# A change to a kernel

A Trainium2 kernel in raw Bass. Each change is traced through the code before it is run; then its result is given, and at the end why.

## The inputs

From the reference program:

~~~python
D_MODEL = 1024
BATCH = 1
SEQ = 2048
DEPTH = 1
DEC_BATCH = 8
DEC_SEQ = 8
PAST_LEN = 4096
PAGE_SIZE = 128
N_MIXERS = 4
W_GRP = D_MODEL // N_MIXERS
D_IN = 9 * W_GRP
LRU_HEADS = 4
LRU_HD = W_GRP // LRU_HEADS
LRU_CONV = 4
LRU_C = 8.0
SCONV_W = 3
S5_CH = 16
S5_GROUPS = W_GRP // S5_CH
S5_STATE = 64
ATT_HEADS = 4
HEAD_DIM = W_GRP // ATT_HEADS
PATTERNS = ((128, 1), (512, 4), (2048, 16))
MAX_WINDOW = 2048
Q_BLK = 128
REL_BUCKETS = 32
REL_MAX_DIST = 2048
N_GROUPS = 4
EXP_PER_GROUP = 8
N_EXPERTS = N_GROUPS * EXP_PER_GROUP
TOP_K = 2
D_EXPERT = 512
MOE_BLK = 128
EPS = 1e-6
NEG = -1e30
kernel_name = 'hybrid_parallel_groups_decode_step'
~~~

The reference program's inputs, by name, type and shape:

~~~text
x_prompt: float32 [1, 2048, 1024]
x_sample: float32 [8, 8, 1024]
c_prompt: float32 [1, 1024]
c_sample: float32 [8, 1024]
state_lru_h: float32 [1, 8, 256]
state_lru_conv: float32 [1, 8, 3, 256]
state_sconv: float32 [1, 8, 2, 256]
state_s5_re: float32 [1, 8, 16, 64]
state_s5_im: float32 [1, 8, 16, 64]
cache_win_k: float32 [1, 8, 2048, 4, 64]
cache_win_v: float32 [1, 8, 2048, 4, 64]
rel_bias: float32 [32, 4]
mod_w: float32 [1, 1024, 6144]
mod_b: float32 [1, 6144]
norm_mix: float32 [1, 1024]
norm_ffn: float32 [1, 1024]
w_in: float32 [1, 1024, 2304]
lru_conv_w: float32 [1, 4, 256]
lru_conv_b: float32 [1, 256]
lru_wa: float32 [1, 4, 64, 64]
lru_ba: float32 [1, 256]
lru_wx: float32 [1, 4, 64, 64]
lru_bx: float32 [1, 256]
lru_lambda: float32 [1, 256]
sconv_w: float32 [1, 3, 256]
s5_log_dt: float32 [1, 16]
s5_a_re: float32 [1, 16, 64]
s5_a_im: float32 [1, 16, 64]
s5_b_re: float32 [1, 16, 64, 16]
s5_b_im: float32 [1, 16, 64, 16]
s5_c_re: float32 [1, 16, 16, 64]
s5_c_im: float32 [1, 16, 16, 64]
s5_d: float32 [1, 256]
s5_glu_w: float32 [1, 256, 512]
s5_glu_b: float32 [1, 512]
q_norm: float32 [1, 64]
k_norm: float32 [1, 64]
out_norm: float32 [1, 1024]
w_out: float32 [1, 1024, 1024]
router_g_w: float32 [1, 1024, 4]
router_g_b: float32 [1, 4]
router_e_w: float32 [1, 1024, 32]
router_e_b: float32 [1, 32]
moe_w_gate: float32 [1, 32, 1024, 512]
moe_w_up: float32 [1, 32, 1024, 512]
moe_w_down: float32 [1, 32, 512, 1024]
~~~

## The kernel

This version passes the check below. Parts that the changes do not touch are left out, as marked.

~~~python
from contextlib import ExitStack
import numpy as np
import concourse.bass as bass
from concourse import mybir
F32 = mybir.dt.float32
I32 = mybir.dt.int32
ALU = mybir.AluOpType
ACT = mybir.ActivationFunctionType
AX = mybir.AxisListType
P = 128
D = 1024
KT = D // P
TP = 2048
NB, NS = 8, 8
T = TP + NB * NS
W = 256
NT = -(-T // P)
# ... lines 18 to 23 left out
GH = 8
# ... lines 25 to 37 left out
L2 = 640
L3 = 2064
GRP, EPG, NE = 4, 8, 32
MOEB = 256
NBLK = (2 * T + NE * (MOEB - 1)) // MOEB
# ... lines 43 to 48 stand in the diff
DE = 512
FIRST = ["c_silu", "glu_done", "glu_gelu", "glu_y", "h_ready", "hs_ready", "ld_modw0", "ld_modw1",
         "ld_modw2", "ld_modw3", "ld_qkvw", "ld_s5", "ld_vec", "ld_gatew", "ld_wz0", "ld_wz1", "ld_wz2",
         "ld_x0", "ld_x1", "ld_x2", "ld_x3", "ld_x4", "lru_par", "lru_y", "lru_w", "lru_h", "lru_g", "mixer_done", "modT_mm",
         "modT_ready", "mod_mm", "mod_row", "mx_free0", "mx_free1", "mx_free2", "mx_free3", "mx_free4", "mx_full", "norm1_mm",
# ... lines 54 to 56 left out
SECOND = ["att_exp", "att_max", "att_o", "att_pT", "att_ptA", "att_ptV", "att_pv", "att_s", "comb_done", "dest_ready", "gu_mm",
          "h2T_mm", "h2T_ready", "h2_ready", "h2_stored", "hT_mm", "hT_ready", "h_ready2", "lg_free", "lg_mm", "mrg_d",
          "mrg_e", "mrg_o", "mrg_sqrt", "mrg_ss", "odT_mm", "odT_ready", "prj_free", "prj_mm", "qb_ready",
          "route_const", "route_done", "rt_e", "rt_mm", "rt_oh", "rt_x", "silu", "smp_exp", "smp_max", "smp_o", "smp_pT",
          "smp_pt", "smp_pv", "smp_s", "tok_copied", "w_loads", "x1_ready", "x1_sqrt", "x1_ss", "x1_var", "xT_mm", "xtA", "xtV",
          "yA", "yV", "y_mm", "tab_mm", "tab_done",
# ... lines 63 to 71 left out
def build(nc, A, O):
    with ExitStack() as ctx:
        sems = {}
        def S(name):
            name = AGAIN.get(name, name)
            if name not in sems:
                sems[name] = ctx.enter_context(nc.semaphore(name))
            return sems[name]
        def linker(eng, name):
            count = [0]
            def link(ins):
                count[0] += 1
                ins.then_inc(S(name), 1)
                eng.wait_ge(S(name), count[0])
# ... lines 86 to 88 left out
        def take(n, at=None):
            if at is None:
                at = top[0]
                top[0] += n
            assert at + n <= 53200, (at, n)
            return arena[:, at:at + n]
        bank = [ctx.enter_context(nc.psum_tensor(f"bank{i}", [P, 512], F32)) for i in range(8)]
# ... lines 96 to 183 left out
        wg = take(2 * 4096).rearrange("p (s k n) -> p s k n", s=2, k=KT)
        wu = take(2 * 4096).rearrange("p (s k n) -> p s k n", s=2, k=KT)
        wd = take(2 * 4096).rearrange("p (s k n) -> p s k n", s=2, k=4)
        xg = take(2 * 1024).rearrange("p (s d) -> p s d", s=2)
# ... lines 188 to 197 stand in the diff
        bexp = take(NBLK).bitcast(I32)
        used = take(NSUB).bitcast(I32)
        zero_i = take(NPAIR).bitcast(I32)
        rt = [take(NT * 32).rearrange("p (i e) -> p i e", i=NT) for _ in range(6)]
        rs = take(NT * 8 * 3).rearrange("p (n i e) -> p n i e", n=3, i=NT)
# ... lines 203 to 208 left out
        io_i = rs.rearrange("p n i e -> p (n i e)")[:, 0:32].bitcast(I32)
        sub_i = rs.rearrange("p n i e -> p (n i e)")[:, 32:32 + NSUB].bitcast(I32)
# ... lines 211 to 237 left out
        tok_d = dram("tok_d", (NSLOT, 1), I32)
# ... lines 239 to 245 left out
        SCHEDULE += [("row", i) for i in range(NT + 3)]
# ... lines 247 to 287 left out
        def flag(eng, b):
            return eng.value_load(used[0:1, bass.ds(b, 1)], min_val=0, max_val=1)
        def if_used(eng, u, work, signals):
            if u is None:
                work()
                return
            with eng.If(u > 0):
                work()
            with eng.Else():
                for name, before, n in signals:
                    if not (isinstance(before, int) and before == 0):
                        eng.wait_ge(S(name), before)
                    eng.sem_inc(S(name), n)
        def groups(eng, body, signals):
            body(0)
            with eng.Fori(1, LAST) as it:
                if_used(eng, flag(eng, it * 8), lambda: body(it), signals(it))
            if_used(eng, flag(eng, LAST * 8), lambda: body(LAST), signals(LAST))
# ... lines 306 to 316 left out
        def _(sp):
# ... lines 318 to 356 left out
            def bar(step, n):
                if n == 1:
                    for q in range(2):
                        sp.wait_ge(S(f"st_k{q}"), 16 * (9 - q))
                    sp.wait_ge(S("st_qkT"), 16 * NT)
                    sp.wait_ge(S("st_zero_ye"), 16 * 12)
                barrier(sp)(step, n)
            def tab(step):
# ... lines 365 to 381 left out
                for h in range(4):
                    sp.dma_start(t1[:, h, :], bass.AP(tensor=sk1_d.tensor, offset=h * P * L1 + 127, ap=[[L1 - 1, P], [1, 256]])).then_inc(S("ld_t1"), 16)
                    sp.dma_start(t2[:, h, :], bass.AP(tensor=sk2_d.tensor, offset=h * P * L2 + 127, ap=[[L2 - 1, P], [1, 512]])).then_inc(S("ld_t1"), 16)
# ... lines 385 to 447 left out
            def moe(step):
                sp.wait_ge(S("route_done"), 1)
                parts = (("wg", "gu_mm", wg), ("wu", "gu_mm", wu), ("wd", "y_mm", wd))
                def block_(it, s, u):
                    b = it * 8 + 4 * s
                    e = sp.value_load(bexp[0:1, bass.ds(it * 2 + s, 1)], min_val=0, max_val=NE - 1)
                    def work():
                        for name, used_by, w in parts:
                            if not isinstance(it, int) or it > 0:
                                sp.wait_ge(S(used_by), b - 4)
                            sp.dma_start(w[:, s].rearrange("p k n -> p (k n)"),
                                         A[name][bass.ds(e, 1)].rearrange("o p n -> (o p) n")).then_inc(S(f"ld_{name}{s}"), 16)
                    if_used(sp, u, work, [(f"ld_{name}{s}", it * 16, 16) for name, used_by, w in parts])
                def body(it):
# ... lines 462 to 464 left out
            def comb(step):
# ... lines 466 to 478 left out
                for q in range(4):
                    sp.wait_ge(S(f"st_out{q}"), 16 * len(range(q, NT, 4)))
# ... lines 481 to 487 left out
        def _(pool):
# ... lines 489 to 500 left out
            def lru(step, j):
# ... lines 502 to 508 left out
                hh, cc = buf[7 + j], buf[0]
                rows = slice(j * P, j * P + P)
                pool.dma_start(O["p_lru_h"][rows], buf[1][:, TP - 1:TP], allow_slow_non_contiguous=True).then_inc(S("st_mix"), 16)
# ... lines 512 to 555 left out
            def out(step):
                row = {"outA": 0, "outB": 2, "outC": 4}[step[0]]
                pool.wait_ge(S("out_normed"), OUTN[step[0]])
                for j in range(2):
                    pool.dma_start(mix_d[row + j], buf[3 + j][:, 0:T]).then_inc(S("st_mixd"), 16)
# ... lines 561 to 565 left out
            def route(step):
                link(pool.memset(zero_i, 0))
                link(pool.iota(tids, pattern=[[P, NT]], base=0, channel_multiplier=1))
                link(pool.iota(io_i, pattern=[[1, 32]], base=-64, channel_multiplier=0))
                link(pool.iota(sub_i, pattern=[[HB, NSUB]], base=0, channel_multiplier=0))
                link(pool.memset(tri, 1.0))
                link(pool.affine_select(out=tri, in_=tri, compare_op=ALU.is_gt, fill=0.0, base=0, pattern=[[1, P]], channel_multiplier=-1))
                pool.dma_start(tok_d.rearrange("(p b) o -> p (b o)", p=P), zero_i).then_inc(S("st_zero"), 16)
                pool.sem_inc(S("route_const"), 1)
                pool.wait_ge(S("st_zero"), 16)
                pool.wait_ge(S("dest_ready"), 1)
# ... lines 577 to 586 stand in the diff
            def moe(step):
                def pair(it, q):
                    b, s = it * 4 + q, q % 2
                    if not (isinstance(b, int) and b < 2):
                        pool.wait_ge(S("xT_mm"), 2 * b - 2)
                        pool.sem_inc(S("xg_turn"), 1)
                        pool.wait_ge(S(f"ld_xg{s}"), it * 32 + 16 * (q // 2))
                    pool.tensor_copy(tokc[:, s:s + 1], toks[:, bass.ds(b, 1)]).then_inc(S("tok_copied"), 1)
                    pool.wait_ge(S("tok_copied"), b + 1)
                    pool.sem_inc(S("xg_turn"), 1)
                    pool.indirect_dma_start(out=xg[:, s], out_offset=None, in_=h2_d,
                                            in_offset=bass.IndirectOffsetOnAxis(ap=tokc[:, s:s + 1], axis=0)).then_inc(S(f"ld_xg{s}"), 16)
# ... lines 599 to 601 left out
                def body(it):
                    for q in range(4):
                        pair(it, q)
                groups(pool, body, lambda it: [("tok_copied", it * 4, 4)])
            def comb(step):
                for q in range(NT):
# ... lines 608 to 610 left out
                    for k in range(2):
                        pool.indirect_dma_start(out=cy[0:r, q % 4, k], out_offset=None, in_=ye_d,
                                                in_offset=bass.IndirectOffsetOnAxis(ap=dest[0:r, q, k:k + 1], axis=0)).then_inc(S(f"ld_cy{q % 4}"), 16)
# ... lines 614 to 616 left out
        def _(act):
            link = linker(act, "act_own")
            def mod(step):
                act.wait_ge(S("ld_vec"), 16 * 5)
                link(act.activation(cS, cT, ACT.Silu))
# ... lines 622 to 628 left out
            def s5par(step):
# ... lines 630 to 634 left out
                link(act.activation(s5p[:, 13], s5p[:, 4], ACT.Exp, scale=float(CL)))
# ... lines 636 to 708 left out
            def out(step):
                act.wait_ge(S("mixer_done"), ORD[step])
                for j in range(2):
                    link(act.activation(buf[j][:, 0:T], buf[7 + j][:, 0:T], ACT.Square))
                act.sem_inc(S("out_sq"), 1)
                act.wait_ge(S("out_var"), OUTN[step[0]])
                link(act.activation(buf[2][:, 0:T], buf[2][:, 0:T], ACT.Sqrt))
                act.sem_inc(S("out_sqrt"), 1)
# ... lines 717 to 731 left out
                    act.sem_inc(S("qk_sqrt"), 1)
# ... lines 733 to 740 left out
                    act.sem_inc(S("qkT_ready"), 1)
            def bar(step, n):
# ... lines 743 to 745 left out
                if n == 4:
                    for q in range(2):
                        act.wait_ge(S(f"st_ye{q}"), 32 * NSUB // 2)
# ... lines 749 to 789 left out
            def mrg(i):
                r = rows(i)
                if i < NT - 1:
# ... lines 793 to 824 left out
            def route(step):
                act.wait_ge(S("rt_x"), 1)
                link(act.activation(rs[:, 0, :, 0:4], rs[:, 0, :, 0:4], ACT.Exp))
                link(act.activation(rs[:, 1, :, 0], rs[:, 1, :, 0], ACT.Exp))
                act.sem_inc(S("rt_e"), 1)
            def moe(step):
                act.wait_ge(S("route_done"), 1)
                def xt_half(p, s, u):
                    def work():
# ... lines 834 to 873 stand in the diff
                 "row": parts((nrm, 2), (mrg, 0), (logits, 3), (turned, 2)), "route": route, "moe": moe})
        @block.vector
        def _(dve):
            link = linker(dve, "dve_own")
            TT, STT, TS = dve.tensor_tensor, dve.scalar_tensor_tensor, dve.tensor_scalar
            def bc(ap, w):
                return ap.unsqueeze(2).broadcast_to([ap.shape[0], ap.shape[1], w])
            def s5par(step):
                ar, ai, ldt, stp, ex, ang, mag, co, si, abr, abi, zr, zi, m8, t1, t2 = (s5p[:, n] for n in range(16))
                BX, BY, CX, CY = (s5b[:, n] for n in range(4))
# ... lines 884 to 888 left out
                def reduce_angle(dst, shift):
                    link(TS(dst, ang, shift, None, ALU.add))
                    link(TS(mag, dst, float(0.5 / np.pi), 12582912.0, ALU.mult, ALU.add))
                    link(TS(mag, mag, 12582912.0, None, ALU.subtract))
                    link(STT(dst, mag, -6.28125, dst, ALU.mult, ALU.add))
                    link(STT(dst, mag, float(-(2 * np.pi - 6.28125)), dst, ALU.mult, ALU.add))
                    link(TS(dst, dst, 3.1415925, -3.1415925, ALU.min, ALU.max))
                reduce_angle(t1, 0.0)
                reduce_angle(t2, float(np.pi / 2))
                lam = V("lam")
                link(TS(sm[:, 0:2], lam, -1.0, None, ALU.mult))
# ... lines 900 to 903 left out
                link(TS(sm[:, 6:8], y, 2.0, None, ALU.add))
# ... lines 905 to 907 left out
                link(TS(sm[:, 12:14], sm[:, 10:12], 0.0, 1.0 / 17, ALU.mult, ALU.add))
                for q in (15, 13, 11, 9, 7, 5, 3, 1):
                    link(TT(sm[:, 12:14], sm[:, 12:14], sm[:, 10:12], ALU.mult))
                    link(TS(sm[:, 12:14], sm[:, 12:14], 1.0 / q, None, ALU.add))
                link(TT(sm[:, 12:14], sm[:, 12:14], sm[:, 6:8], ALU.mult))
                link(TS(sm[:, 12:14], sm[:, 12:14], 2.0, None, ALU.mult))
                link(STT(sm[:, 12:14], sm[:, 0:2], 0.0, sm[:, 12:14], ALU.max, ALU.add))
                link(TS(sm[:, 8:10], sm[:, 12:14], -4.0, None, ALU.mult))
# ... lines 916 to 922 left out
                link(STT(zr, abr, 1.0, ar, ALU.subtract, ALU.mult))
# ... lines 924 to 1037 left out
            def s5prep(step, j):
                X, Y, CX, CY = (s5b[:, n, GH * j:GH * j + GH] for n in range(4))
                gs = slice(GH * j, GH * j + GH)
# ... lines 1041 to 1068 left out
            def s5(step, j):
                gs = slice(GH * j, GH * j + GH)
# ... lines 1071 to 1136 left out
            def out(step):
                row = {"outA": 0, "outB": 2, "outC": 4}[step[0]]
                for c, (t0, w) in enumerate(CHUNKS):
                    n = base[step] + c
                    dve.wait_ge(S("mx_full"), n + 1)
                    link(TS(buf[2][:, t0:t0 + w], mx(n)[:, 0:w], 1.0 / W, EPS, ALU.mult, ALU.add))
                    dve.sem_inc(S(f"mx_free{n % RB}"), 1)
                dve.sem_inc(S("out_var"), 1)
                dve.wait_ge(S("out_sqrt"), OUTN[step[0]])
                link(dve.reciprocal(buf[2][:, 0:T], buf[2][:, 0:T]))
                for j in range(2):
                    link(STT(buf[3 + j][:, 0:T], buf[7 + j][:, 0:T], V("out_norm", row + j), buf[2][:, 0:T], ALU.mult, ALU.mult))
                dve.sem_inc(S("out_normed"), 1)
                dve.wait_ge(S("st_mixd"), 32 * OUTN[step[0]])
                dve.sem_inc(S("mixer_done"), 1)
# ... lines 1152 to 1172 left out
            def att(step):
# ... lines 1174 to 1196 left out
                def outs(u):
                    if u % 4 == 3:
                        bk = u // 4
                        dve.wait_ge(S("att_pv"), u + 1)
                        link(dve.tensor_copy(ost[:, bk % 2, :, 0:64], bank[4 + bk % 2][:, 0:256].rearrange("p (h c) -> p h c", h=4)))
                        dve.sem_inc(S("att_o"), 1)
# ... lines 1203 to 1309 left out
            def route(step):
                g, e = lg[:, :, 0:4], lg[:, :, 4:36]
                link(dve.memset(hh[HB:P], 0.0))
                link(dve.memset(lg[64:128, NT - 1], 0.0))
# ... lines 1314 to 1316 left out
                it4 = io32[:, 0:4].unsqueeze(1).broadcast_to([P, NT, 4])
                it32 = io32.unsqueeze(1).broadcast_to([P, NT, 32])
                m1, m2, gx = rs[:, 2, :, 0], rs[:, 2, :, 1], rs[:, 0, :, 0:4]
                oh1, oh2, em, t, R, tot = rt
                one4 = rs[:, 2, :, 4:8]
                def first_max(dst, src, mx_, iota, tmp, w):
                    link(dve.tensor_reduce(mx_, src, AX.X, ALU.max))
                    link(TT(tmp, src, bc(mx_, w), ALU.is_equal))
                    link(TT(tmp, tmp, iota, ALU.mult))
                    link(dve.tensor_reduce(rs[:, 2, :, 2], tmp, AX.X, ALU.min))
                    link(TT(dst, iota, bc(rs[:, 2, :, 2], w), ALU.is_equal))
                first_max(one4, g, m1, it4, gx, 4)
                link(TT(gx, g, bc(m1, 4), ALU.subtract))
                link(TS(rs[:, 1, :, 4:8], one4, 1e30, -1e30, ALU.mult, ALU.add))
                for q in range(4):
                    link(TT(em[:, :, 8 * q:8 * q + 8], e[:, :, 8 * q:8 * q + 8], bc(rs[:, 1, :, 4 + q], 8), ALU.add))
                first_max(oh1, em, m1, it32, t, 32)
                link(STT(em, oh1, -2e30, em, ALU.mult, ALU.add))
                first_max(oh2, em, m2, it32, t, 32)
                link(TT(rs[:, 1, :, 0], m2, m1, ALU.subtract))
                dve.sem_inc(S("rt_x"), 1)
                link(dve.memset(oh1[64:128, NT - 1], 0.0))
                link(dve.memset(oh2[64:128, NT - 1], 0.0))
# ... lines 1340 to 1350 left out
                for i in range(NT):
                    link(TT(R[:, i], R[:, i], cnt, ALU.add))
                    link(TT(cnt, cnt, tot[:, i], ALU.add))
                link(TS(pad, cnt, 1.0 / MOEB, (MOEB - 1.0) / MOEB - (MOEB - 1.0) / (2 * MOEB), ALU.mult, ALU.add))
                link(TS(pad, pad, 12582912.0, None, ALU.add))
                link(TS(pad, pad, 12582912.0, float(MOEB), ALU.subtract, ALU.mult))
                link(dve.tensor_tensor_scan(ends, on, pad, 0.0, ALU.mult, ALU.add))
                link(TT(bs, ends, pad, ALU.subtract))
# ... lines 1359 to 1367 stand in the diff
                first = bc(sub4[:, :, 0], 32)
                link(TT(cmpc[0:1], over(ends), first, ALU.is_le))
                link(dve.tensor_reduce(zsum[0:1], cmpc[0:1], AX.X, ALU.add))
                link(TS(zsum[0:1], zsum[0:1], float(NE - 1), None, ALU.min))
                link(dve.tensor_copy(bexp[0:1], zsum[0:1]))
                link(TT(cnt, cnt, bs, ALU.add))
                link(TT(cmpb[0:1], over(bs), first, ALU.is_le))
                link(TT(cmpb[0:1], cmpb[0:1], cmpc[0:1], ALU.subtract))
                link(TT(cmpb[0:1], cmpb[0:1], over(cnt), ALU.mult))
                link(dve.tensor_reduce(zsum[0:1], cmpb[0:1], AX.X, ALU.add))
# ... lines 1378 to 1381 left out
                gp, ex, p1 = rs[:, 2, :, 0], rs[:, 1, :, 0], rs[:, 1, :, 1]
                link(dve.tensor_reduce(gp, gx, AX.X, ALU.add))
                link(dve.reciprocal(gp, gp))
                link(TS(p1, ex, 1.0, None, ALU.add))
                link(dve.reciprocal(p1, p1))
                link(TT(gate[:, :, 0], p1, gp, ALU.mult))
                link(TT(gate[:, :, 1], gate[:, :, 0], ex, ALU.mult))
            def moe(step):
                def xt_half(p, s, u):
                    def work():
# ... lines 1392 to 1434 stand in the diff
                    r = rows(q)
                    g = g2r[0:r, int(q == NT - 1)]
                    dve.wait_ge(S(f"ld_cy{q % 4}"), 32 * (q // 4 + 1))
                    dve.wait_ge(S(f"ld_cx{q % 4}"), 16 * (q // 4 + 1))
                    y1, y2 = cy[0:r, q % 4, 0], cy[0:r, q % 4, 1]
                    link(TS(y1, y1, gate[0:r, q, 0:1], None, ALU.mult))
                    link(STT(y1, y2, gate[0:r, q, 1:2], y1, ALU.mult, ALU.add))
# ... lines 1442 to 1448 left out
        def _(pe):
            mm = pe.matmul
            def mod(step):
                pe.wait_ge(S("ones_ready"), 1)
                pe.wait_ge(S("c_silu"), 1)
                for n in range(12):
# ... lines 1455 to 1458 left out
                    for k in range(KT):
                        mm(o, cS[:, k, :], modw[:, n % 4, k, :], start=(k == 0), stop=False)
                    mm(o, ones[0:1, 0:9], modb[0:1, n * 512:(n + 1) * 512], start=False, stop=True).then_inc(S("mod_mm"), 1)
# ... lines 1462 to 1465 left out
            def norm1(step):
                for c, (t0, w) in enumerate(CHUNKS):
                    if c:
                        pe.wait_ge(S("norm1_var"), c)
                    for k in range(KT):
                        n = c * KT + k
                        pe.wait_ge(S("norm1_sq"), n + 1)
                        mm(bank[0][:, 0:w], ones, sq1[:, n % 2, 0:w], start=(k == 0), stop=(k == KT - 1)).then_inc(S("norm1_mm"), 1)
            def z(step, i):
# ... lines 1475 to 1479 left out
                for c, (t0, w) in enumerate(CHUNKS):
# ... lines 1481 to 1483 left out
                    for k in range(KT):
                        ins = mm(bank[n % 2][:, 0:w], wz[:, i % 3, k, :], hT[:, k, t0:t0 + w], start=(k == 0), stop=(k == KT - 1))
                    ins.then_inc(S("z_mm"), 1)
            def lru(step, j):
                pe.wait_ge(S("lru_y"), j + 1)
                pe.wait_ge(S("ld_gatew"), 16)
                for q in range(2):
                    for c, (t0, w) in enumerate(CHUNKS):
                        n = base[step] + 5 * q + c
                        mx_take(pe, n)
                        mm(mx(n)[:, 0:w], gatew[:, 2 * q + j, :], buf[1][:, t0:t0 + w], start=True, stop=True).then_inc(S("mx_full"), 1)
# ... lines 1495 to 1512 left out
            def s5(step, j):
# ... lines 1514 to 1519 left out
                for g in range(GH):
                    for q, e in enumerate((emat, emat2)):
                        n = b0 + 2 * g + q
                        mx_take(pe, n)
                        mm(mx(n)[:, 0:NC], e[:, g, :], ub[:, g, :], start=True, stop=True).then_inc(S("mx_full"), 1)
                pe.wait_ge(S("s5_g"), j + 1)
                for q in range(4):
                    n = b0 + 16 + q
                    mx_take(pe, n)
                    mm(mx(n), jmat, gg[:, 2 * q:2 * q + 2, :], start=True, stop=True).then_inc(S("mx_full"), 1)
                n = b0 + 20
                mx_take(pe, n)
                mm(mx(n)[:, 0:64], jmat, hb[:, :, NCP:NC], start=True, stop=True).then_inc(S("mx_full"), 1)
                pe.wait_ge(S("s5_h"), j + 1)
                pe.wait_ge(S("toep_ready"), 16 * CL * (j + 1))
                for g in range(GH):
# ... lines 1536 to 1538 left out
                    mm(mx(n)[:, 0:NC], ff[:, g, 1:CL + 1, :], hb[:, g, :], start=False, stop=True).then_inc(S("mx_full"), 1)
# ... lines 1540 to 1550 left out
            def out(step):
                pe.wait_ge(S("out_sq"), OUTN[step[0]])
                for c, (t0, w) in enumerate(CHUNKS):
                    n = base[step] + c
                    mx_take(pe, n)
                    for j in range(2):
                        ins = mm(mx(n)[:, 0:w], ones, buf[j][:, t0:t0 + w], start=(j == 0), stop=(j == 1))
                    ins.then_inc(S("mx_full"), 1)
# ... lines 1559 to 1581 left out
            def tab(step):
                pe.wait_ge(S("ld_tab"), 32)
                for c in range(7):
                    w = min(512, L1 + L2 + L3 - 512 * c)
                    mm(bank[c][0:4, 0:w], rbx[0:33], tabc[0:33, 512 * c:512 * c + w], start=True, stop=True).then_inc(S("tab_mm"), 1)
            def att(step):
# ... lines 1588 to 1590 left out
                def scores(u):
# ... lines 1592 to 1596 left out
                    mm(bank[u % 2][:, 0:128 * len(vt)], qkT[rr, h // 2, q], qkT[rr, 2 + h // 2, k], start=True, stop=True).then_inc(S("att_s"), 1)
                def turn(u):
                    vt = BLOCKS[u // 4][4]
                    pe.wait_ge(S("att_exp"), u + 1)
                    if u >= 2:
                        pe.wait_ge(S("att_ptA" if u % 2 else "att_ptV"), u // 2)
                    for c in range(len(vt)):
                        ins = pe.transpose(bank[2 + u % 2][:, c * P:(c + 1) * P], pp[:, u % 4, c * P:(c + 1) * P], ident)
                    ins.then_inc(S("att_pT"), 1)
# ... lines 1606 to 1623 left out
            def smp(step):
# ... lines 1625 to 1627 left out
                for hf in range(2):
                    for b4 in range(4):
# ... lines 1630 to 1634 left out
                        for c, (c0, w) in enumerate(((0, 512), (512, 512), (1024, 256))):
                            for hp in range(2):
                                mm(bank[c][rr, 0:w], qb[:, b, hp, :], kc[:, b % 2, hp, c0:c0 + w], start=(hp == 0), stop=(hp == 1),
                                   tile_position=(0, 32 * b4))
# ... lines 1639 to 1654 left out
                    for b4 in range(4):
# ... lines 1656 to 1660 left out
                        mm(bank[6][rr, 0:256], spt[0:8, 10, rr], vn[0:8, b], start=False, stop=True,
                           tile_position=(0, 32 * b4)).then_inc(S("smp_pv"), 1)
# ... lines 1663 to 1670 left out
            def prj(i):
# ... lines 1672 to 1675 left out
                for q in range(2):
                    if i:
                        pe.wait_ge(S("prj_free"), 2 * i - 1 + q)
                    for k in range(KT):
                        l = mixl[:, i % 3, k, 0:r] if k < 6 else odt[:, i % 2, k - 6, 0:r]
                        ins = mm(bank[q][0:r], l, wo[:, k, 512 * q:512 * q + 512], start=(k == 0), stop=(k == KT - 1))
# ... lines 1682 to 1692 left out
            def logits(i):
# ... lines 1694 to 1697 left out
                for k in range(KT):
                    mm(bank[5][0:r, 0:36], h2T[:, i % 2, k, 0:r], rw[:, k, :], start=(k == 0), stop=False)
                mm(bank[5][0:r, 0:36], ones[0:1, 0:r], rb[0:1, :], start=False, stop=True).then_inc(S("lg_mm"), 1)
            def route(step):
# ... lines 1702 to 1704 left out
                mm(bank[0][:, :], tri, mf[:, 0:512], start=True, stop=True)
                mm(bank[1][:, 0:32], tri, mf[:, 512:544], start=True, stop=True)
                mm(bank[2][:, :], ones, mf[:, 0:512], start=True, stop=True)
                mm(bank[3][:, 0:32], ones, mf[:, 512:544], start=True, stop=True).then_inc(S("rt_mm"), 1)
            def moe(step):
                pe.wait_ge(S("route_done"), 1)
                def turn(it, m, u):
                    s = m % 2
# ... lines 1713 to 1777 stand in the diff
def _bucket(n):
    n = np.asarray(n).astype(np.int32)
    nf = np.maximum(n, 1).astype(np.float32)
    large = 16 + (np.log(nf / 16) / np.log(2048 / 16) * 16).astype(np.int32)
    return np.where(n < 16, n, np.minimum(large, BK - 1)).astype(np.int32)
def _table_constants():
# ... lines 1784 to 1790 left out
    for d, n in ((d1, near(d1) * 1), (d2, mid(d2) * 1 + far(d2)), (d3, near(d3) * 1 + mid(d3) + far(d3))):
        oh = (np.arange(BK)[:, None] == _bucket(np.clip(d, 0, None))[None]) * (n > 0)
        add = np.where(n > 0, np.log(np.maximum(n, 1)), NEG)
        out.append(np.concatenate([oh, add[None]], axis=0))
    return np.concatenate(out, axis=1).astype(np.float32)
# ... lines 1796 to 1802 left out
def layout(i):
    f = {}
    x = np.concatenate([i["x_prompt"][0], i["x_sample"].reshape(NB * NS, D)], axis=0)
    f["xT"] = x.T.reshape(KT, P, T).transpose(1, 0, 2)
    c = np.concatenate([i["c_prompt"], i["c_sample"]], axis=0)
# ... lines 1808 to 1813 left out
    two = lambda v: np.asarray(v)[0].reshape(-1, 2, P).transpose(2, 1, 0).reshape(P, -1)
    half = lambda v: np.asarray(v)[0].reshape(2, P).T
    vec = [_columns(i["norm_mix"][0]), two(i["lru_conv_w"]), half(i["lru_conv_b"]), half(i["lru_ba"]), half(i["lru_bx"]),
           half(i["lru_lambda"]), two(i["sconv_w"]), half(i["s5_d"]), _columns(i["s5_glu_b"][0]), _columns(i["out_norm"][0]),
# ... lines 1818 to 1821 left out
    f["vec"] = np.concatenate(vec, axis=1)
# ... lines 1823 to 1880 left out
~~~

## The check

Each version is built for the chip and then run in the instruction-level simulator with its race detector on. The run must end, and the outputs must be finite and agree with the reference within bounds. A version can fail by a data race, a semaphore race, a deadlock, NaN or inf, wrong values, a read of memory that it has not written, or a refusal by the build. The simulator fills memory that was never written with NaN and refuses most reads of bytes that still belong to an earlier tile.

## Change 1, to the kernel above

~~~diff
--- before.py
+++ after.py
@@ -43,6 +43,7 @@
 NPAIR = 2 * NBLK
 NSUB = 4 * NBLK
 HB = 64
+HALF = (slice(0, HB), slice(HB, P))
 NSLOT = NBLK * MOEB
 LAST = NBLK // 2 - 1
 assert NBLK % 2 == 0
@@ -188,10 +189,12 @@
         xgT = take(2 * 1024).rearrange("p (s k t) -> p s k t", s=2, k=KT)
         gs = take(512)
         hh = take(512)
-        hhT = take(512).rearrange("p (s k t) -> p s k t", s=2, k=4)
+        hhT = take(1024).rearrange("p (s k t) -> p s k t", s=2, k=4)
         yb = take(2 * 512).rearrange("p (s d) -> p s d", s=2)
         dest = take(NT * 2).bitcast(I32).rearrange("p (i k) -> p i k", k=2)
         gate = take(NT * 2).rearrange("p (i k) -> p i k", k=2)
+        tdst = take(NT * 2).bitcast(I32).rearrange("p (i k) -> p i k", k=2)
+        slot = take(3 * NT * 2).rearrange("p (n i k) -> p n i k", n=3, k=2)
         tids = take(NT).bitcast(I32)
         toks = take(NPAIR).bitcast(I32)
         tokc = take(2).bitcast(I32)
@@ -577,10 +580,10 @@
                 for i in range(NT):
                     r = rows(i)
                     for k in range(2):
-                        pool.indirect_dma_start(out=tok_d, out_offset=bass.IndirectOffsetOnAxis(ap=dest[0:r, i, k:k + 1], axis=0),
+                        pool.indirect_dma_start(out=tok_d, out_offset=bass.IndirectOffsetOnAxis(ap=tdst[0:r, i, k:k + 1], axis=0),
                                                 in_=tids[0:r, i:i + 1], in_offset=None).then_inc(S("st_tok"), 16)
                 pool.wait_ge(S("st_tok"), 16 * 2 * NT)
-                pool.dma_start(toks, tok_d.rearrange("(b p) o -> p (b o)", p=P), allow_slow_non_contiguous=True).then_inc(S("ld_toks"), 16)
+                pool.dma_start(toks, tok_d.rearrange("(p b) o -> p (b o)", p=P)).then_inc(S("ld_toks"), 16)
                 pool.wait_ge(S("ld_toks"), 16)
                 pool.wait_ge(S("h2_stored"), 1)
                 pool.wait_ge(S("route_done"), 1)
@@ -834,40 +837,51 @@
                         act.wait_ge(S("xT_mm"), p * 2 + 2)
                         act.copy(xgT[:, s, 4:8], bank[1][:, :].rearrange("p (k t) -> p k t", k=4)).then_inc(S("xtA"), 1)
                     if_used(act, u, work, [("xtA", p, 1)])
-                def silu(b, n, u):
+                def silu(n, s, u):
+                    b = n * 2 + s
                     def work():
                         act.wait_ge(S("gu_mm"), b + 1)
-                        if not (isinstance(b, int) and b == 0):
-                            act.wait_ge(S("h_ready2"), b)
-                        act.activation(gs[0:HB], bank[2 + n % 2][HB:P, :], ACT.Silu).then_inc(S("silu"), 1)
+                        if not (isinstance(n, int) and n == 0):
+                            act.wait_ge(S("h_ready2"), b - 1)
+                        act.activation(gs[HALF[s]], bank[2 + s][HALF[1 - s], :], ACT.Silu).then_inc(S("silu"), 1)
                     if_used(act, u, work, [("silu", b, 1)])
-                def out(it, q, u):
-                    b, s = it * 8 + q, q % 2
-                    stored = it * 128 + 32 * (q // 2)
+                def out(n, s, u):
+                    b = n * 2 + s
                     def work():
                         act.wait_ge(S("y_mm"), b + 1)
-                        if not (isinstance(b, int) and b < 2):
-                            act.wait_ge(S(f"st_ye{s}"), stored)
+                        if not (isinstance(n, int) and n == 0):
+                            act.wait_ge(S(f"st_ye{s}"), n * 32)
                         act.copy(yb[HB:P, s], bank[4 + s][HB:P, :]).then_inc(S("yA"), 1)
                         act.wait_ge(S("yA"), b + 1)
                         act.dma_start(ye_d[bass.ds(b * HB, HB), 512:1024], yb[HB:P, s]).then_inc(S(f"st_ye{s}"), 16)
                         act.wait_ge(S("yV"), b + 1)
                         act.dma_start(ye_d[bass.ds(b * HB, HB), 0:512], yb[0:HB, s]).then_inc(S(f"st_ye{s}"), 16)
-                    if_used(act, u, work, [("yA", b, 1), (f"st_ye{s}", stored, 32)])
+                    if_used(act, u, work, [("yA", b, 1), (f"st_ye{s}", n * 32, 32)])
+                def unit(n, first, ahead, before):
+                    own, two = (None if first else flag(act, n * 2)), flag(act, n * 2 + 1)
+                    def halves():
+                        silu(n, 0, None)
+                        silu(n, 1, two)
+                    if_used(act, own, halves, [("silu", n * 2, 2)])
+                    if ahead is not None:
+                        xt_half(n + 2, ahead, flag(act, n * 2 + 4))
+                    if before is not None:
+                        outs(n - 1, *before)
+                    return own, two
+                def outs(n, own, two):
+                    def halves():
+                        out(n, 0, None)
+                        out(n, 1, two)
+                    if_used(act, own, halves, [("yA", n * 2, 2), ("st_ye0", n * 32, 32), ("st_ye1", n * 32, 32)])
                 def body(it):
                     last = isinstance(it, int) and it == LAST
-                    for q in range(8):
-                        b = it * 8 + q
-                        if not (last and q == 7):
-                            silu(b + 1, q + 1, flag(act, b + 1))
-                        if q % 2 == 0 and not (last and q == 6):
-                            xt_half(it * 4 + q // 2 + 1, (q // 2 + 1) % 2, flag(act, b + 2))
-                        if q:
-                            out(it, q - 1, flag(act, b - 1))
-                    out(it, 7, flag(act, it * 8 + 7))
+                    before = None
+                    for q in range(4):
+                        before = unit(it * 4 + q, q == 0, None if last and q >= 2 else q % 2, before)
+                    outs(it * 4 + 3, *before)
                 xt_half(0, 0, None)
-                silu(0, 0, None)
-                groups(act, body, lambda it: [("silu", it * 8 + 1, 8), ("xtA", it * 4 + 1, 4), ("yA", it * 8, 8),
+                xt_half(1, 1, flag(act, 2))
+                groups(act, body, lambda it: [("silu", it * 8, 8), ("xtA", it * 4 + 2, 4), ("yA", it * 8, 8),
                                               ("st_ye0", it * 128, 128), ("st_ye1", it * 128, 128)])
             run({"mod": mod, "s5par": s5par, "norm1": norm1, "z": z, "A": lru, "s5": s5, "glu": glu,
                  "outA": out, "outB": out, "outC": out, "qkv": qkv, "bar": bar, "tab": tab, "att": att, "smp": smp,
@@ -1359,9 +1373,15 @@
                 link(TT(R, R, bs.unsqueeze(1).broadcast_to([P, NT, 32]), ALU.add))
                 for k, oh in enumerate((oh1, oh2)):
                     link(TT(t, oh, R, ALU.mult))
-                    link(dve.tensor_reduce(rs[:, 2, :, 2], t, AX.X, ALU.add))
-                    link(dve.tensor_copy(dest[:, :, k], rs[:, 2, :, 2]))
+                    link(dve.tensor_reduce(slot[:, 0, :, k], t, AX.X, ALU.add))
+                flat = slot.rearrange("p n i k -> p n (i k)")
+                link(TS(flat[:, 1], flat[:, 0], 1.0 / P, -(P - 1.0) / (2 * P), ALU.mult, ALU.add))
+                link(TS(flat[:, 1], flat[:, 1], 12582912.0, None, ALU.add))
+                link(TS(flat[:, 1], flat[:, 1], 12582912.0, None, ALU.subtract))
+                link(TS(flat[:, 2], flat[:, 0], float(NPAIR), None, ALU.mult))
+                link(STT(tdst.rearrange("p i k -> p (i k)"), flat[:, 1], 1.0 - P * NPAIR, flat[:, 2], ALU.mult, ALU.add))
                 dve.sem_inc(S("dest_ready"), 1)
+                link(dve.tensor_copy(dest, slot[:, 0]))
                 def over(ap):
                     return ap[0:1].unsqueeze(1).broadcast_to([1, NBLK, 32])
                 sub4 = sub0[0:1].rearrange("p (b q) -> p b q", q=4)
@@ -1392,43 +1412,55 @@
                         dve.wait_ge(S("xT_mm"), p * 2 + 1)
                         dve.tensor_copy(xgT[:, s, 0:4], bank[0][:, :].rearrange("p (k t) -> p k t", k=4)).then_inc(S("xtV"), 1)
                     if_used(dve, u, work, [("xtV", p, 1)])
-                def hidden(b, n, u):
+                def hidden(n, s, u):
+                    b = n * 2 + s
                     def work():
                         dve.wait_ge(S("silu"), b + 1)
-                        if not (isinstance(b, int) and b == 0):
-                            dve.wait_ge(S("hT_mm"), b)
-                        TT(hh[0:HB], gs[0:HB], bank[2 + n % 2][0:HB, :], ALU.mult).then_inc(S("h_ready2"), 1)
+                        if not (isinstance(n, int) and n == 0):
+                            dve.wait_ge(S("hT_mm"), n)
+                        TT(hh[HALF[s]], gs[HALF[s]], bank[2 + s][HALF[s], :], ALU.mult).then_inc(S("h_ready2"), 1)
                     if_used(dve, u, work, [("h_ready2", b, 1)])
-                def hturned(b, n, u):
+                def hturned(n, m, u):
                     def work():
-                        dve.wait_ge(S("hT_mm"), b + 1)
-                        if not (isinstance(b, int) and b < 2):
-                            dve.wait_ge(S("y_mm"), b - 1)
-                        dve.tensor_copy(hhT[:, n % 2], bank[6][:, :].rearrange("p (k t) -> p k t", k=4)[:, :, 0:HB]).then_inc(S("hT_ready"), 1)
-                    if_used(dve, u, work, [("hT_ready", b, 1)])
-                def out(it, q, u):
-                    b, s = it * 8 + q, q % 2
+                        dve.wait_ge(S("hT_mm"), n + 1)
+                        if not (isinstance(n, int) and n < 2):
+                            dve.wait_ge(S("y_mm"), n * 2 - 2)
+                        dve.tensor_copy(hhT[:, m], bank[6][:, :].rearrange("p (k t) -> p k t", k=4)).then_inc(S("hT_ready"), 1)
+                    if_used(dve, u, work, [("hT_ready", n, 1)])
+                def out(n, s, u):
+                    b = n * 2 + s
                     def work():
                         dve.wait_ge(S("y_mm"), b + 1)
-                        if not (isinstance(b, int) and b < 2):
-                            dve.wait_ge(S(f"st_ye{s}"), it * 128 + 32 * (q // 2))
+                        if not (isinstance(n, int) and n == 0):
+                            dve.wait_ge(S(f"st_ye{s}"), n * 32)
                         dve.tensor_copy(yb[0:HB, s], bank[4 + s][0:HB, :]).then_inc(S("yV"), 1)
                     if_used(dve, u, work, [("yV", b, 1)])
+                def outs(n, own, two):
+                    def halves():
+                        out(n, 0, None)
+                        out(n, 1, two)
+                    if_used(dve, own, halves, [("yV", n * 2, 2)])
+                def unit(n, m, first, ahead, before):
+                    own, two = (None if first else flag(dve, n * 2)), flag(dve, n * 2 + 1)
+                    def halves():
+                        hidden(n, 0, None)
+                        hidden(n, 1, two)
+                    if_used(dve, own, halves, [("h_ready2", n * 2, 2)])
+                    if ahead is not None:
+                        xt_half(n + 2, ahead, flag(dve, n * 2 + 4))
+                    if before is not None:
+                        outs(n - 1, *before)
+                    hturned(n, m, own)
+                    return own, two
                 def body(it):
                     last = isinstance(it, int) and it == LAST
-                    for q in range(8):
-                        b = it * 8 + q
-                        hturned(b, q, None if q == 0 else flag(dve, b))
-                        if q % 2 == 0 and not (last and q == 6):
-                            xt_half(it * 4 + q // 2 + 1, (q // 2 + 1) % 2, flag(dve, b + 2))
-                        if not (last and q == 7):
-                            hidden(b + 1, q + 1, flag(dve, b + 1))
-                        if q:
-                            out(it, q - 1, flag(dve, b - 1))
-                    out(it, 7, flag(dve, it * 8 + 7))
+                    before = None
+                    for q in range(4):
+                        before = unit(it * 4 + q, q % 2, q == 0, None if last and q >= 2 else q % 2, before)
+                    outs(it * 4 + 3, *before)
                 xt_half(0, 0, None)
-                hidden(0, 0, None)
-                groups(dve, body, lambda it: [("hT_ready", it * 8, 8), ("xtV", it * 4 + 1, 4), ("h_ready2", it * 8 + 1, 8), ("yV", it * 8, 8)])
+                xt_half(1, 1, flag(dve, 2))
+                groups(dve, body, lambda it: [("h_ready2", it * 8, 8), ("xtV", it * 4 + 2, 4), ("yV", it * 8, 8), ("hT_ready", it * 4, 4)])
             def comb(step):
                 dve.wait_ge(S("ld_g2"), 16 * 9)
                 for q in range(NT):
@@ -1713,65 +1745,83 @@
                     x = xg[:, s].rearrange("p (q k) -> p k q", k=KT)
                     def work():
                         pe.wait_ge(S(f"ld_xg{s}"), it * 32 + 16 * (m // 2) + 16)
+                        if not (isinstance(it, int) and it == 0 and m == 0):
+                            pe.wait_ge(S("xtA"), it * 4 + m)
+                            pe.wait_ge(S("xtV"), it * 4 + m)
                         for h in range(2):
                             for k in range(4):
                                 ins = pe.transpose(bank[h][:, k * P:(k + 1) * P], x[:, 4 * h + k, :], ident)
                             ins.then_inc(S("xT_mm"), 1)
                     if_used(pe, u, work, [("xT_mm", (it * 4 + m) * 2, 2)])
-                def up(it, q, u):
-                    b, n, ws, s = it * 8 + q, q % 2, q // 4, (q // 2) % 2
-                    t = slice(HB * n, HB * n + HB)
+                def up(n, q, s, u):
+                    b, ws, t = n * 2 + s, q // 2, HALF[s]
                     def work():
-                        pe.wait_ge(S("xtA"), it * 4 + q // 2 + 1)
-                        pe.wait_ge(S("xtV"), it * 4 + q // 2 + 1)
-                        for name in ("wg", "wu"):
-                            pe.wait_ge(S(f"ld_{name}{ws}"), it * 16 + 16)
-                        if not (isinstance(b, int) and b < 2):
+                        if not (isinstance(n, int) and n == 0):
                             pe.wait_ge(S("h_ready2"), b - 1)
                         for k in range(KT):
-                            mm(bank[2 + n][HB:P, :], xgT[:, s, k, t], wg[:, ws, k, :], start=(k == 0), stop=(k == KT - 1), tile_position=(0, HB))
-                            ins = mm(bank[2 + n][0:HB, :], xgT[:, s, k, t], wu[:, ws, k, :], start=(k == 0), stop=(k == KT - 1), tile_position=(0, 0))
+                            mm(bank[2 + s][HALF[1 - s], :], xgT[:, q % 2, k, t], wg[:, ws, k, :], start=(k == 0), stop=(k == KT - 1),
+                               tile_position=(0, HB * (1 - s)))
+                            ins = mm(bank[2 + s][HALF[s], :], xgT[:, q % 2, k, t], wu[:, ws, k, :], start=(k == 0), stop=(k == KT - 1),
+                                     tile_position=(0, HB * s))
                         ins.then_inc(S("gu_mm"), 1)
                     if_used(pe, u, work, [("gu_mm", b, 1)])
-                def hturn(b, u):
+                def hturn(n, u):
                     def work():
                         hq = hh.rearrange("p (q k) -> p k q", k=4)
-                        pe.wait_ge(S("h_ready2"), b + 1)
-                        if not (isinstance(b, int) and b == 0):
-                            pe.wait_ge(S("hT_ready"), b)
+                        pe.wait_ge(S("h_ready2"), n * 2 + 2)
+                        if not (isinstance(n, int) and n == 0):
+                            pe.wait_ge(S("hT_ready"), n)
                         for k in range(4):
                             ins = pe.transpose(bank[6][:, k * P:(k + 1) * P], hq[:, k, :], ident)
                         ins.then_inc(S("hT_mm"), 1)
-                    if_used(pe, u, work, [("hT_mm", b, 1)])
-                def down(it, q, u):
-                    b, n, ws = it * 8 + q, q % 2, q // 4
+                    if_used(pe, u, work, [("hT_mm", n, 1)])
+                def down(n, q, s, u):
+                    b, ws = n * 2 + s, q // 2
                     def work():
-                        pe.wait_ge(S("hT_ready"), b + 1)
-                        pe.wait_ge(S(f"ld_wd{ws}"), it * 16 + 16)
-                        if not (isinstance(b, int) and b < 2):
+                        if not (isinstance(n, int) and n == 0):
                             pe.wait_ge(S("yA"), b - 1)
                             pe.wait_ge(S("yV"), b - 1)
                         for k in range(4):
-                            mm(bank[4 + n][0:HB, :], hhT[:, n, k, :], wd[:, ws, k, 0:512], start=(k == 0), stop=(k == 3), tile_position=(0, 0))
-                            ins = mm(bank[4 + n][HB:P, :], hhT[:, n, k, :], wd[:, ws, k, 512:1024], start=(k == 0), stop=(k == 3), tile_position=(0, HB))
+                            mm(bank[4 + s][0:HB, :], hhT[:, q % 2, k, HALF[s]], wd[:, ws, k, 0:512], start=(k == 0), stop=(k == 3),
+                               tile_position=(0, 0))
+                            ins = mm(bank[4 + s][HB:P, :], hhT[:, q % 2, k, HALF[s]], wd[:, ws, k, 512:1024], start=(k == 0), stop=(k == 3),
+                                     tile_position=(0, HB))
                         ins.then_inc(S("y_mm"), 1)
                     if_used(pe, u, work, [("y_mm", b, 1)])
+                def downs(it, q, own, two):
+                    n = it * 4 + q
+                    def halves():
+                        pe.wait_ge(S("hT_ready"), n + 1)
+                        pe.wait_ge(S(f"ld_wd{q // 2}"), it * 16 + 16)
+                        down(n, q, 0, None)
+                        down(n, q, 1, two)
+                    if_used(pe, own, halves, [("y_mm", n * 2, 2)])
+                def unit(it, q, ahead, before):
+                    n = it * 4 + q
+                    own, two = (None if q == 0 else flag(pe, n * 2)), flag(pe, n * 2 + 1)
+                    def halves():
+                        pe.wait_ge(S("xtA"), n + 1)
+                        pe.wait_ge(S("xtV"), n + 1)
+                        for name in ("wg", "wu"):
+                            pe.wait_ge(S(f"ld_{name}{q // 2}"), it * 16 + 16)
+                        up(n, q, 0, None)
+                        up(n, q, 1, two)
+                    if_used(pe, own, halves, [("gu_mm", n * 2, 2)])
+                    if ahead:
+                        turn(*((it, q + 2) if q < 2 else (it + 1, q - 2)), flag(pe, n * 2 + 4))
+                    if before is not None:
+                        downs(it, q - 1, *before)
+                    hturn(n, own)
+                    return own, two
                 def body(it):
                     last = isinstance(it, int) and it == LAST
-                    for q in range(8):
-                        b = it * 8 + q
-                        if not (last and q == 7):
-                            up(*((it, q + 1) if q < 7 else (it + 1, 0)), flag(pe, b + 1))
-                        hturn(b, None if q == 0 else flag(pe, b))
-                        if q % 2 == 0 and not (last and q == 6):
-                            turn(*((it, q // 2 + 1) if q < 6 else (it + 1, 0)), flag(pe, b + 2))
-                        if q:
-                            down(it, q - 1, flag(pe, b - 1))
-                    down(it, 7, flag(pe, it * 8 + 7))
+                    before = None
+                    for q in range(4):
+                        before = unit(it, q, not (last and q >= 2), before)
+                    downs(it, 3, *before)
                 turn(0, 0, None)
-                up(0, 0, None)
-                groups(pe, body, lambda it: [("gu_mm", it * 8 + 1, 8), ("hT_mm", it * 8, 8),
-                                             ("xT_mm", it * 8 + 2, 8), ("y_mm", it * 8, 8)])
+                turn(0, 1, flag(pe, 2))
+                groups(pe, body, lambda it: [("gu_mm", it * 8, 8), ("hT_mm", it * 4, 4), ("xT_mm", it * 8 + 4, 8), ("y_mm", it * 8, 8)])
             run({"mod": mod, "norm1": norm1, "z": z, "A": lru, "s5prep": s5prep, "s5": s5, "glu": glu,
                  "outA": out, "outB": out, "outC": out, "qkv": qkv, "bar": barrier(pe), "tab": tab, "att": att, "smp": smp,
                  "row": parts((prj, 1), (logits, 3), (mrg, 0), (turn_h2, 2)), "route": route, "moe": moe})
~~~

### Trace

1. Hunks in order:
 - HALF names partitions 0:64 and 64:128.
 - hhT doubles; tdst and slot are new.
 - Pool scatters by tdst and reads tok_d as "(p b)".
 - ACT: silu and out are regrouped into units n of two halves s (banks 2-5, gs, yb; sems silu, yA, st_ye). xt_half runs two units ahead.
 - DVE route: slot, tdst, later dest.
 - DVE moe: hidden, hturned, outs per unit (hh, hhT, bank 6).
 - PE: turn gains xtA/xtV waits; up, hturn, downs per unit. hT_mm and hT_ready now count units.

2. Constants. NT = 17, NBLK = (4224 + 8160)//256 = 48, NPAIR = 96, NSUB = 192, LAST = 23. hhT: 1024 = 2*4*128, so t = 128, matching bank[6] as (k=4, t=128). slot: 102 = 3*17*2. Growth is 512 + 34 + 102 = 648 words. The arena base and several takes are left out, so the total against 53200 cannot be formed.

3. Does tdst name the right row? For slot d = 128b + p, the read view puts (p, b) at row 96p + b = 96d + b(1 - 12288). flat[:,1] is d/128 - 127/256, rounded by adding and subtracting 12582912 in separate instructions. A remainder of 0 gives b - 0.496, 127 gives b + 0.496; both round to b. Products stay below 1.18 million, exact in fp32. d = 12287: b = 95, 1179552 - 95*12287 = 12287, the last row. d = 128: 12288 - 12287 = 1. Both agree.

4. Who writes tdst and dest before their reads? The STT into tdst is linked, then `dve.sem_inc(S("dest_ready"), 1)`, and Pool waits on that. dest is copied after that signal, but its printed reader is Pool's comb, behind Pool's `wait_ge(S("route_done"), 1)`. The route_done increment is left out; the printed DVE code continues with linked work after the dest copy. rs[:, 2, :, 2] loses a write with no later printed reader. The zero fill of tok_d already covers all rows in the same view, so padding slots read token 0.

5. Partition legality. s=0: wg to bank[2][64:128] at column 64, wu to [0:64] at column 0. s=1: wg to bank[3][0:64] at column 0, wu to [64:128] at column 64. Each tile position equals its output's start partition. silu s=1 moves bank[3][0:64] to gs[64:128]; hidden s=1 uses gs[64:], hh[64:], bank[3][64:], all starting at 64. The two accumulation groups in a bank lie in different quadrants, which the Trainium skill's PSUM page treats as independent.

6. gs and banks 2/3. For b = 2n+s the previous user is b-2, whose hidden makes h_ready2 = b-1. Both silu and up wait for b-1. n=1, s=0: wait 1; n=1, s=1: wait 2; n=95, s=1: wait 190. That hidden followed its silu through `wait_ge(S("silu"), b + 1)`, so the one wait covers both readers.

7. hh. hidden(n) waits hT_mm >= n, meaning hturn(n-1) finished. hturn(n) waits h_ready2 >= 2n+2, so it needs both halves or the skip count. With `two` clear, hh[64:128] is stale: is it defined? Route's `link(dve.memset(hh[HB:P], 0.0))` covers the first unit, later ones hold finite products. Those columns land in hhT[..., 64:128], which down(n,1) would read, and it is skipped by the same flag.

8. hhT and bank 6. hturned(n) waits hT_mm >= n+1 and y_mm >= 2n-2; down(n-2) is the slot's reader and brings y_mm to 2(n-2)+2 = 2n-2. hturn(n) waits hT_ready >= n, freeing bank 6.

9. xgT with look-ahead two. turn(n+2) follows up(n) on PE, and xt_half(n+2) overwrites the slot up(n) reads. ACT issues it after silu(n,*), which waited gu_mm up to 2n+2; DVE after hidden(n,*), which waited on silu. The PE page further gives matmuls completing in program order. If own is clear, up(n) read nothing, and up(n-2) was waited for two units earlier. Banks 0/1: the old gate sat in up; turn(p) now waits xtA >= p and xtV >= p, i.e. xt_half(p-1). For p=1 it is 1; p=2 needs 2, both from the preamble.

10. xg. Pool's pair b waits xT_mm >= 2b-2, turn(b-2) done. Turn(it+1, 1) waits ld_xg1 >= (it+1)*32+16, the first pair on that slot in group it+1. Its flag is sub 2 of the group's first block, so Pool has entered that group too.

11. Are the flags monotone enough for own=None and nesting? A pair of subs lies in one block of four; within a block sub 2q+1 used implies 2q used. Groups enter on flag it*8, so q=0 is used. Look-ahead index n*2+4 reaches at most 23*8+6 = 190 < 192 for the last group.

12. Counters at a skipped group: gu_mm 8it (+8), hT_mm 4it (+4), xT_mm 2(4it+2) = 8it+4 (+8), y_mm 8it; ACT silu 8it, xtA 4it+2, yA 8it, st_ye 128it; DVE alike. it=1: 12 for xT_mm, from six turns. At LAST xtA overshoots by two only when skipped, with no reader afterwards.

13. Removed waits: up's xtA, xtV, ld_wg and ld_wu waits move into halves; down's hT_ready and ld_wd waits into downs. sp reloads at gu_mm or y_mm >= 8it+4s-4, exactly the four subs of the old block. Weight slot q//2 matches.

14. Banks 4/5 and yb. down waits yA, yV >= b-1. out waits st_ye{s} >= 32n, two stores of 16 per prior unit. ACT cannot store the low half before yV >= b+1. The final total 32*96 matches bar's 32*NSUB//2.

15. Deadlock walk, unit n. PE: up(n), turn(n+2), downs(n-1), hturn(n). ACT: silu(n), xt_half(n+2), outs(n-1). DVE: hidden(n), xt_half(n+2), outs(n-1), hturned(n). turn(n+2) needs xt_half(n+1), from the previous unit; downs(n-1) needs hturned(n-1), previous unit; outs(n-1) needs downs(n-1), ahead of hturn(n). At group end PE's downs(3) needs hturned(3), which DVE does before its outs(3). No cycle. Live flags per engine are about five, and fewer loads occur than before; the register limit is not stated by the Trainium skill.

16. Weighing. No fault was met. The riskiest new access is overwriting xgT slot q%2 two units ahead; ACT's `act.wait_ge(S("gu_mm"), b + 1)` before it closes it. What stays open is the arena total, through left-out takes. The forecast is that the version passes.

Verdict before the run: it passes the check (chance of passing: 85 in 100).

### Result

The version passed the check. It also gave the right result on a Trainium2 chip.

## Why change 1 passed

A near version failed with a data race:

~~~text
PsumBankConflict: PSUM bank conflict (core 0): PE WRITE(bank0) and the earlier DVE READ(bank0) both use PSUM bank 0, partitions 0-31, and nothing orders them: the earlier instruction is DVE instruction #1722 and engine PE is only synchronized with DVE instructions through #1715.
Prior Instruction I-10108 : DVE TensorCopy wait:S[qk_sqrt]>=1 out=[dt.float32@arena_set+28889:[[53200, 128], [1, 512]]] in=[dt.float32@bank0_set:[[512, 128], [1, 512]]]  update:S[qkT_ready]++1
[cut]
~~~

From that version to this one:

~~~diff
--- before.py
+++ after.py
@@ -1746,4 +1746,7 @@
                     def work():
                         pe.wait_ge(S(f"ld_xg{s}"), it * 32 + 16 * (m // 2) + 16)
+                        if not (isinstance(it, int) and it == 0 and m == 0):
+                            pe.wait_ge(S("xtA"), it * 4 + m)
+                            pe.wait_ge(S("xtV"), it * 4 + m)
                         for h in range(2):
                             for k in range(4):
~~~

The easiest place to break is PSUM banks 0 and 1. `turn(0, 0, None)` and `turn(0, 1, flag(pe, 2))` now run one after the other on PE, and both write these banks. The old order put `up` between two turns, and its waits on `xtA` and `xtV` also drained the banks. Those waits now sit in the unit's `halves`, after both preamble turns. In this version `turn` waits `S("xtA")` and `S("xtV")` for `it * 4 + m`. That is 1 for the second turn and 2 for the third, so the previous unit's copies have finished.

The near version lacks exactly these waits. Its message reports a PE write to bank0 after a DVE read that nothing orders. The message does not name the PE instruction, so it is likely the second turn's transposes. The DVE copy waits for 1, increments by 1 and moves 512 words from bank0, which fits `xt_half(0, 0, None)`. Its printed names `qk_sqrt` and `qkT_ready` are likely reused semaphores through `AGAIN.get(name, name)`; that table is left out.

The message gives the deciding rule: a PE write must be ordered behind another engine's read of the same bank and quadrant. The Trainium skill's PSUM page agrees per bank and quadrant, and calls an overlap a hardware error. The near version on a chip is not run.

The trace in hindsight. The forecast was right. Step 9 decided it: "the old gate sat in up; turn(p) now waits xtA >= p and xtV >= p", with 1 and 2 for the next two turns. The near version's race is the absence of that wait. Step 16 named the xgT slot as the riskiest access, while the near run failed on bank 0. The pass settles the arena total that steps 2 and 16 left open, and the register doubt of step 15. Step 4 leaned on the left-out increment of `route_done`, and step 15's "about five" live flags was an estimate.

To carry over. When a change issues a producer further ahead or moves a consumer's waits, list every buffer those waits guarded, PSUM source banks included. Check that the next write to each bank still waits for every engine's last read.
